# A change to a kernel

A Trainium2 kernel in raw Bass. Each change is traced through the code before it is run; then its result is given, and at the end why.

## The inputs

From the reference program:

~~~python
D_MODEL = 1024
BATCH = 1
SEQ = 512
DEPTH = 1
CONV_GROUPS = 8
ATTN_HEADS = 8
HEAD_DIM = D_MODEL // (CONV_GROUPS + ATTN_HEADS)
CONV_WIDTH = CONV_GROUPS * HEAD_DIM
ATTN_WIDTH = ATTN_HEADS * HEAD_DIM
MIX_WIDTH = CONV_WIDTH + ATTN_WIDTH
IN_WIDTH = 3 * CONV_WIDTH + 3 * ATTN_WIDTH
CONV_K = 3
MOBA_BLOCK = 256
MOBA_TOPK = 3
ATTN_Q_CHUNK = 64
PEER_HEADS = 8
PEER_NKEYS = 128
PEER_N_EXPERTS = PEER_NKEYS * PEER_NKEYS
PEER_DKEY = 256
PEER_TOPK = 16
PEER_TOKEN_CHUNK = 128
NORM_EPS = 1e-6
NEG_INF = -1e30
kernel_name = "hybrid_conv_moba_peer_block"
_drawn_inputs = setup_inputs
def setup_inputs(seed: int = 0) -> dict:
    key = jax.random.key(seed)
    ks = jax.random.split(key, 16)
    D = D_MODEL
    def nrm(k, shape, scale):
        return jax.random.normal(k, shape, jnp.float32) * scale
    return {
        "x": nrm(ks[0], (BATCH, SEQ, D), 1.0),
        "c": nrm(ks[1], (BATCH, D), 1.0),
        "ada_w": nrm(ks[2], (DEPTH, D, 6 * D), 0.5 * D ** -0.5),
        "ada_b": nrm(ks[3], (DEPTH, 6 * D), 0.02),
        "mix_pre_gain": 1.0 + nrm(ks[4], (DEPTH, D), 0.02),
        "mix_post_gain": 1.0 + nrm(ks[5], (DEPTH, D), 0.02),
        "w_in": nrm(ks[6], (DEPTH, D, IN_WIDTH), D ** -0.5),
        "conv_w": nrm(ks[7], (DEPTH, CONV_K, CONV_WIDTH), CONV_K ** -0.5),
        "group_gain": 1.0 + nrm(ks[8], (DEPTH, MIX_WIDTH), 0.02),
        "w_out": nrm(ks[9], (DEPTH, MIX_WIDTH, D), MIX_WIDTH ** -0.5),
        "ffn_pre_gain": 1.0 + nrm(ks[10], (DEPTH, D), 0.02),
        "ffn_post_gain": 1.0 + nrm(ks[11], (DEPTH, D), 0.02),
        "peer_wq": nrm(ks[12], (DEPTH, D, PEER_HEADS * PEER_DKEY), D ** -0.5),
        "peer_keys": nrm(ks[13], (DEPTH, PEER_HEADS, 2, PEER_NKEYS, PEER_DKEY // 2), (PEER_DKEY // 2) ** -0.5),
        "peer_u": nrm(ks[14], (DEPTH, PEER_N_EXPERTS, D), D ** -0.5),
        "peer_v": nrm(ks[15], (DEPTH, PEER_N_EXPERTS, D), D ** -0.5),
    }
def setup_inputs(seed=0):
    import zlib
    import numpy as np
    out = dict(_drawn_inputs(seed))
    spreads = {}
    factors = {}
    for name, (base, spread) in spreads.items():
        noise = np.random.default_rng([zlib.crc32(name.encode()), seed]).standard_normal(out[name].shape)
        drawn = base * np.exp(spread * noise) if base else spread * noise
        out[name] = __import__('jax').numpy.asarray(drawn.astype(out[name].dtype))
    for name, factor in factors.items():
        out[name] = (out[name] * factor).astype(out[name].dtype)
    return out
~~~

## The kernel

This version passes the check below. Parts that the changes do not touch are left out, as marked.

~~~python
from contextlib import ExitStack
import numpy as np
import concourse.bass as bass
from concourse import mybir
from concourse.alu_op_type import AluOpType as ALU
ACT = mybir.ActivationFunctionType
F32 = mybir.dt.float32
F16 = mybir.dt.float16
BF16 = mybir.dt.bfloat16
U32 = mybir.dt.uint32
AX = mybir.AxisListType
P = 128
D = 1024
T = 512
KC = D // P
TT = T // P
HD = 64
NCONV = 4
NHEAD = 8
PH = 8
NK = 128
K16 = 16
NE = NK
EPS = 1e-6
NEG = -1e30
LOG_EXP_TABLES = 6
W_SCALE = 256.0
G_SCALE = 64.0
UNSCALE = 1.0 / W_SCALE
Y_UNSCALE = 1.0 / (W_SCALE * G_SCALE)
PG1, PG1P, PGG, PG2, PG2P, PB, PCW = 0, 8, 16, 24, 32, 40, 88
NPAR = 88 + 3 * NCONV
SH1, SC1, GT1, SH2, SC2, GT2 = (8 * j for j in range(6))
WIN_ORDER = list(range(12, 24)) + [t for j in range(NCONV) for t in (4 + j, 8 + j, j)]
NORM_ORDER = (0, 4, 1, 5, 2, 6, 7, 3)
SUM_STEP = (10, 12, 19, 21, 28, 29, 37, 38)
STEPS = SUM_STEP[-1] + 4
PAIRS = [("ada", 2 * j) for j in range(8)]
# ... lines 39 to 45 left out
STAT_MIX = 2 * KC
STAT2 = 2 * KC + 1
SLOTS = 4
RING = 4
SPLIT0 = {"win": 0, "wout": 24, "wq": 32, "u": 48, "v": 48 + NE}
PAIR_AT = {p: n for n, p in enumerate(PAIRS)}
ADA_SEEN = {}
# ... lines 53 to 57 left out
UNITS = TT * PH
GTOK = 8
GCH = T // GTOK
G0 = UNITS + 8
GBLK = 64
NV_S0 = SPLIT0["v"]
class Chain:
    def __init__(self, eng, sem):
        self.eng, self.sem, self.base, self.n = eng, sem, 0, 0
    def mark(self, ins):
        self.n += 1
        ins.then_inc(self.sem, 1)
        return self.n
    def settle(self, n=None):
        self.eng.wait_ge(self.sem, self.base + (self.n if n is None else n))
    def link(self, ins):
        self.mark(ins)
        self.settle()
    def enter(self, it, steps):
        self.start, self.base, self.n = self.n, it * steps + self.n, 0
    def leave(self, steps, times):
        assert self.n == steps, (self.n, steps)
        self.base, self.n = 0, self.start + steps * times
def build(nc, xT, c_row, par, ada, win, wout, wq, keys, u, v, out):
    a_dram = nc.dram_tensor("act_spill", (NE, P, T), F32, kind="Internal").ap()
    g_dram = nc.dram_tensor("gate_spill", (T // GBLK, P, NK, GBLK), F32, kind="Internal").ap()
    with ExitStack() as ctx:
        def sb(name, shape, dt=F32):
            return ctx.enter_context(nc.sbuf_tensor(name, shape, dt))
        def sem(name):
            return ctx.enter_context(nc.semaphore(name))
        bank = [ctx.enter_context(nc.psum_tensor(f"bank{b}", [P, 512], F32)) for b in range(8)]
# ... lines 90 to 95 left out
        y_sb = sb("y_sb", [P, KC, T])
        big = sb("big", [P, 16384])
        par_sb = sb("par_sb", [P, NPAR])
# ... lines 99 to 116 left out
        def carve(at, shape):
            n = int(np.prod(shape))
            v_ = big[:, at:at + n]
            names = " ".join(f"a{j}" for j in range(len(shape)))
            if len(shape) > 1:
                v_ = v_.rearrange(f"p ({names}) -> p {names}", **{f"a{j}": s for j, s in enumerate(shape)})
            return v_, at + n
        x_rstd, _ = carve(0, (KC, T))
        mix_out, _ = carve(0, (KC, T))
# ... lines 126 to 130 left out
        gcT, at = carve(at, (2, T))
        conv_in, at = carve(at, (4, T + 2))
        probs, at = carve(at, (2, T))
        probsT, at = carve(at, (2, T))
# ... lines 135 to 146 left out
        assert at <= 16384
        y16 = y_sb[:, :, :].rearrange("p a b -> p (a b)").bitcast(F16).rearrange("p (a b) -> p a b", a=KC)
        y_hi, y_lo = y16[:, :, 0:T], y16[:, :, T:2 * T]
        negmax = sb("negmax", [P, 2])
# ... lines 151 to 162 left out
        onehot16 = sb("onehot16", [P, 2, 2, 256])
        sel_i = y_sb[:, 6:8, :]
        sel_v = sb("sel_v", [P, UNITS * K16])
        sel_sum = sb("sel_sum", [P, UNITS])
# ... lines 167 to 169 left out
        scal = sb("scal", [P, 2, 4, GTOK])
        oh = y_sb[:, :, :].rearrange("p a b -> p (a b)").bitcast(F16)
        oh_b = oh[:, 0:2048].rearrange("p (r t n) -> p r t n", r=2, t=GTOK)
        oh_h = oh[:, 2048:4096].rearrange("p (r t n) -> p r t n", r=2, t=GTOK)
# ... lines 174 to 179 left out
        s_hi = sem("hi_ready")
        s_lo = sem("lo_ready")
        s_tile = sem("tile_done")
        s_evac = [sem(f"tile_evacuated{j}") for j in range(2)]
        s_c = sem("c_in")
        s_silu = sem("silu_ready")
# ... lines 186 to 188 left out
        s_stat = sem("squares_summed")
        s_sqd = sem("square_to_add_ready")
        s_sqadd = sem("squares_added")
        s_gsum = sem("group_sum_copied")
# ... lines 193 to 242 left out
        PRIMED = 1
        TWO_FREE = 2
        block = ctx.enter_context(nc.Block())
        def apart(eng):
            eng.sem_inc(s_apart, 1)
        def landed(eng, kind, i):
            p = PAIR_AT[(kind, i - i % 2)]
            eng.wait_ge(s_stage[p % SLOTS], 16 * (p // SLOTS + 1))
            return stage[:, p % SLOTS, i % 2, :]
        def landed8(eng, pair0, it, j):
            eng.wait_ge(s_stage[j // 2 % SLOTS], it * 16 + 16 * (pair0 // SLOTS + j // 8 + 1))
            return stage[:, j // 2 % SLOTS, j % 2, :]
        @block.sync
        def _(sp):
            sp.dma_start(par_sb[:, :], par).then_inc(s_par, 16)
            sp.dma_start(silu_c, c_row.to_broadcast([P, D])).then_inc(s_c, 16)
            sp.dma_start(x_sb[:, :, :], xT).then_inc(s_x, 16)
            src = {"ada": ada, "win": win, "wout": wout}
            def load_pair(slot, chunks):
                sp.dma_start(stage[:, slot, :, :], chunks.rearrange("n p f -> p n f")).then_inc(s_stage[slot], 16)
            def freed(p):
                kind, i = PAIRS[p]
                if kind == "ada":
                    sp.wait_ge(s_ada, ADA_SEEN[p])
                else:
                    sp.wait_ge(s_lo, SPLIT0[kind] + i + 2)
# ... lines 269 to 276 left out
            def load_next(w, row, s0, s):
                sp.wait_ge(s_lo, s0 + 2 * s + 2)
                load_pair(s, w[bass.ds(row + 2 * s, 2)])
# ... lines 280 to 283 left out
            def spill_a(c, j):
                sp.wait_ge(s_gelu, c + 1)
                sp.dma_start(a_dram[bass.ds(c, 1)].rearrange("n p t -> p (n t)"),
                             a_out[:, j, :]).then_inc(s_aout[j], 16)
            def group(it, after, row):
                for half in range(2):
                    for s in (2 * half, 2 * half + 1):
                        load_next(after, row, it * 8 + SPLIT0["u"], s)
                    for j in range(4):
                        spill_a(it * 8 + 4 * half + j, j)
            def store_gates(blk, b):
                for r in range(2):
                    sp.wait_ge(s_gev[r], blk * 8 + 8 + PRIMED)
                sp.dma_start(g_dram[bass.ds(blk, 1)].rearrange("n p i t -> p (n i t)"),
                             gate_buf[:, b, :, :].rearrange("p i t -> p (i t)")).then_inc(s_gout[b], 16)
# ... lines 299 to 306 left out
            def load_ag(c, j):
                sp.dma_start(a_in[:, j, :], a_dram[bass.ds(c, 1)].rearrange("n p t -> p (n t)")
                             ).then_inc(s_agin[j], 16)
                sp.dma_start(g_in[:, j, :].rearrange("p (b t) -> p b t", b=T // GBLK),
                             g_dram[:, :, bass.ds(c, 1), :].rearrange("b p i t -> p b (i t)")
                             ).then_inc(s_agin[j], 16)
            def v_group(it, last):
                for half in range(2):
                    if not last:
                        for s in (2 * half, 2 * half + 1):
                            load_next(v, it * 8 + 8, it * 8 + SPLIT0["v"], s)
                    if not (last and half):
                        for j in range(4):
                            sp.wait_ge(s_w32, it * 8 + 4 * half + j + 1)
                            load_ag(it * 8 + 4 * half + 4 + j, j)
# ... lines 322 to 337 left out
        def _(pool):
# ... lines 339 to 353 left out
            ch.link(pool.iota(iota16[:, :], pattern=[[1, K16]], base=0, channel_multiplier=0,
                              allow_small_or_imprecise_dtypes=True))
            pool.memset(conv_in[:, :, 0:2], 0.0).then_inc(s_const, 1)
            pool.wait_ge(s_x, 16)
            pool.wait_ge(s_rstd, 1)
            for kc in range(KC):
                pool.tensor_tensor(out=x_rstd[:, kc, :], in0=x_sb[:, kc, :], in1=rstd[:, 0, :], op=ALU.mult
                                   ).then_inc(s_xr, 1)
            for m, y in enumerate(NORM_ORDER):
                if y < NCONV:
                    i = 12 + 3 * y + 2
                    pool.wait_ge(s_evac[i % 2], i // 2 + 1)
                else:
                    pool.wait_ge(s_ya, y - NCONV + 1)
                pool.wait_ge(s_stat, KC + m - 1)
                pool.tensor_tensor(out=sq[:, m % 2, :], in0=y_sb[:, y, :], in1=y_sb[:, y, :], op=ALU.mult
                                   ).then_inc(s_sq, 1)
            for kc in range(1, KC, 2):
                pool.wait_ge(s_res, kc + 1)
                pool.tensor_tensor(out=x_sb[:, kc, :], in0=x_sb[:, kc, :], in1=tmp[:, 1, :], op=ALU.add
                                   ).then_inc(s_x1[1], 1)
            pool.sem_inc(s_seli, TWO_FREE)
            key_rows = all_i[:, :, :, :].rearrange("p t h k -> p (t h) k")
            steps = 2 * 4
            with pool.Fori(0, UNITS // 2) as it:
                ch.enter(it, steps)
                for r in range(2):
                    pool.wait_ge(s_rank, it * 2 + r + 1)
                    hot = onehot16[:, r, :, :].rearrange("p h (k a) -> p h k a", k=K16)
                    ch.link(pool.tensor_tensor(
                        out=hot, in0=hot,
                        in1=key_rows[:, bass.ds(it * 4 + 2 * r, 2), :].unsqueeze(2).to_broadcast([P, 2, K16, K16]),
                        op=ALU.mult))
                    for w in (8, 4, 2):
                        ch.link(pool.tensor_tensor(out=hot[:, :, :, 0:w], in0=hot[:, :, :, 0:w],
                                                   in1=hot[:, :, :, w:2 * w], op=ALU.add))
                    pool.tensor_tensor(out=sel_i[:, :, bass.ds(it * (2 * K16) + K16 * r, K16)].unsqueeze(3),
                                       in0=hot[:, :, :, 0:1], in1=hot[:, :, :, 1:2], op=ALU.add
                                       ).then_inc(s_seli, 1)
            ch.leave(steps, UNITS // 2)
            pool.wait_ge(s_idx, 1)
            with pool.Fori(0, GCH // 2) as it:
                for r in range(2):
# ... lines 397 to 402 left out
                    for t in range(GTOK):
                        ins = pool.tensor_scalar(oh_b[:, r, t, :], iota_f[:, :], scal[:, r, 1, t:t + 1], None,
                                                 ALU.is_equal)
                    ins.then_inc(s_ohb, 1)
            for kc in range(1, KC, 2):
                pool.wait_ge(s_fres, kc + 1)
                pool.tensor_tensor(out=y_f[:, kc, :], in0=x_sb[:, kc, :], in1=tmp[:, 1, :], op=ALU.add
                                   ).then_inc(s_fin2[1], 1)
        @block.scalar
        def _(act):
            ch = Chain(act, s_act)
            def hi(s, piece):
                act.activation(w_hi[:, s % RING, :, :].rearrange("p a b -> p (a b)"), piece, ACT.Copy,
                               scale=W_SCALE).then_inc(s_hi, 1)
            def hi_at(s):
                if s < SPLIT0["wq"]:
                    kind = "win" if s < SPLIT0["wout"] else "wout"
                    piece = landed(act, kind, s - SPLIT0[kind])
                else:
                    piece = landed8(act, WQ_PAIR0, 0, s - SPLIT0["wq"])
                if s >= RING:
                    act.wait_ge(s_tile, s - RING + 1)
                hi(s, piece)
            def log_exp_tables():
                act.add_instruction(mybir.InstLoadActFuncSet(
                    name=nc.get_next_instruction_name(), engine=mybir.EngineType.Activation, ins=[], outs=[],
                    act_func_set_id=LOG_EXP_TABLES))
            def square(m, src, scale=1.0):
                if m >= 2:
                    act.wait_ge(s_stat, m - 1)
                return act.activation(sq[:, m % 2, :], src, ACT.Square, scale=scale)
            def square_to_add(norm, i, src, scale=1.0):
                if i >= 2:
                    act.wait_ge(s_sqadd, (KC - 2) * norm + max(1, i - 2))
                elif norm == 0:
                    act.wait_ge(s_stat, 2 * KC)
                return act.activation(sq[:, i % 2, :], src, ACT.Square, scale=scale)
            def inverse_root(r, m, src, width):
                act.wait_ge(s_stat, m + 1)
                if r:
                    act.wait_ge(s_rused, r - 1)
                act.activation(rstd[:, r % 2, :], src, ACT.Ln, bias=eps_sb[:, :],
                               scale=1.0 / width).then_inc(s_log, 1)
                act.wait_ge(s_log, r + 1)
                act.activation(rstd[:, r % 2, :], rstd[:, r % 2, :], ACT.Exp, scale=-0.5).then_inc(s_rstd, 1)
            for r in range(2):
                act.sem_inc(s_gev[r], PRIMED)
            act.wait_ge(s_c, 16)
            act.activation(silu_c, silu_c, ACT.Silu).then_inc(s_silu, 1)
# ... lines 452 to 460 left out
            for kc in range(KC):
                act.wait_ge(s_xr, kc + 1)
                act.activation(act_hi[:, kc, :], x_rstd[:, kc, :], ACT.Identity, bias=mod[:, SH1 + kc:SH1 + kc + 1],
                               scale=amul[:, 0, kc:kc + 1]).then_inc(s_acthi, 1)
                if kc in (3, 6):
                    hi_at(2 + kc // 6)
            for i in range(12):
                act.wait_ge(s_tile, i + 1)
                src = bank[i % 2][:, :]
                if i < 4:
                    ins = act.activation(qT[:, i, :], src, ACT.Copy, scale=UNSCALE * HD ** -0.5)
                elif i < 8:
                    ins = act.activation(kT[:, i - 4, :], src, ACT.Copy, scale=UNSCALE)
                else:
                    if i >= 10:
                        act.wait_ge(s_vtr, i - 9)
                    ins = act.activation(vT[:, i % 2, :], src, ACT.Copy, scale=UNSCALE)
                ins.then_inc(s_evac[i % 2], 1)
                hi_at(i + RING)
            for k in range(STEPS):
                if k >= 11 and (k - 11) % 8 == 0 and k < 36:
                    pair = (k - 11) // 8
                    act.wait_ge(s_pv, 8 * pair + 8)
                    act.activation(y_sb[:, NCONV + pair, :], bank[6][:, :], ACT.Copy).then_inc(s_ya, 1)
                if 2 <= k <= UNITS + 1:
                    n, b = k - 2, k % 2
                    w = P * (n % TT + 1)
                    act.wait_ge(s_ptr, n + 1)
                    if n >= 2:
                        act.wait_ge(s_pv, n - 1)
                    act.activation(probsT[:, b, 0:w], bank[4 + b][:, 0:w], ACT.Copy).then_inc(s_pT, 1)
                if k < UNITS:
                    n, b = k, k % 2
                    w = P * (n % TT + 1)
                    act.wait_ge(s_nmax, n + 1)
                    if n >= 2:
                        act.wait_ge(s_ptr, n - 1)
                    act.activation(probs[:, b, 0:w], bank[2 + b][:, 0:w], ACT.Exp, bias=negmax[:, b:b + 1],
                                   accum_out=psum_row[:, b:b + 1]).then_inc(s_exp, 1)
                if k % 3 == 2 and k < 36:
                    i = 12 + k // 3
                    if i % 3 == 0:
                        act.wait_ge(s_tile, i + 1)
                        if i >= 18:
                            act.wait_ge(s_evac[(i - 5) % 2], (i - 5) // 2 + 1)
                        act.activation(gcT[:, i // 3 % 2, :], bank[i % 2][:, :], ACT.Copy,
                                       scale=UNSCALE).then_inc(s_evac[i % 2], 1)
                    hi_at(i + RING)
                for m in range(KC):
                    if k == SUM_STEP[m]:
                        act.wait_ge(s_stat, KC + m + 1)
                        act.wait_ge(s_rused, m // 2 + 1)
                        act.activation(rstd[:, m % 2, :], bank[7][:, :], ACT.Copy).then_inc(s_gsum, 1)
                        if m % 2:
                            act.wait_ge(s_gsum, m + 1)
                            act.activation(rstd[:, :, :], rstd[:, :, :], ACT.Ln, bias=eps_sb[:, :], scale=1.0 / HD
                                           ).then_inc(s_log, 1)
                            act.wait_ge(s_log, m // 2 + 2)
                            act.activation(rstd[:, :, :], rstd[:, :, :], ACT.Exp, scale=-0.5).then_inc(s_rstd, 1)
                    if m % 2 and k == SUM_STEP[m] + 2:
                        for n in (m - 1, m):
                            act.wait_ge(s_act32, n + 1)
                            act.activation(y_hi[:, NORM_ORDER[n], :], tmp[:, n % 2, :], ACT.Copy
                                           ).then_inc(s_acthi, 1)
            for i in range(KC):
                act.wait_ge(s_tile, 24 + i + 1)
                act.activation(mix_out[:, i, :], bank[i % 2][:, :], ACT.Copy, scale=UNSCALE)
                square_to_add(0, i, bank[i % 2][:, :], UNSCALE).then_inc(s_evac[i % 2], 1)
                act.wait_ge(s_evac[i % 2], (24 + i) // 2 + 1)
                act.sem_inc(s_sqd, 1)
                hi_at(24 + i + RING)
            inverse_root(5, STAT_MIX, bank[5][:, :], D)
            for kc in range(KC):
                act.wait_ge(s_x1[kc % 2], kc // 2 + 1)
                square(STAT2 + kc, x_sb[:, kc, :]).then_inc(s_sq, 1)
            inverse_root(6, STAT2 + KC - 1, bank[6][:, :], D)
            for kc in range(KC):
                act.wait_ge(s_act32, KC + kc + 1)
                act.activation(act_hi[:, kc, :], tmp[:, kc % 2, :], ACT.Identity,
                               bias=mod[:, SH2 + kc:SH2 + kc + 1]).then_inc(s_acthi, 1)
            with act.Fori(0, 2) as it:
                for j in range(8):
                    act.wait_ge(s_tile, it * 8 + 32 + j + 1)
                    act.wait_ge(s_ps[j % 2], it * 4 + j // 2 + PRIMED)
                    act.activation(pq[:, j % 2, :], bank[j % 2][:, :], ACT.Copy, scale=UNSCALE
                                   ).then_inc(s_evac[j % 2], 1)
                    hi(32 + j + RING, landed8(act, WQ_PAIR0, it, j + RING))
            def gelu(c, it, j, first=False):
                act.wait_ge(s_tile, c + SPLIT0["u"] + 1)
                if not (first and j < 4):
                    act.wait_ge(s_aout[j % 4], it * 32 + 16 * (j // 4))
                act.activation(a_out[:, j % 4, :], bank[j % 2][:, :], ACT.Gelu_apprx_tanh,
                               scale=UNSCALE).then_inc(s_gelu, 1)
                hi(j, landed8(act, U_PAIR0, it, j + RING))
            for j in range(8):
                gelu(j, 0, j, first=True)
            with act.Fori(1, UNITS // 8) as it:
                for j in range(8):
                    gelu(it * 8 + j, it, j)
            for j in range(8):
                gelu(UNITS + j, UNITS // 8, j)
                if j == 1:
                    act.wait_ge(s_selv, 1)
                    act.activation(sel_v[:, :], sel_v[:, :], ACT.Exp).then_inc(s_selexp, 1)
            def gate_buffers(it, first):
                for b in range(2):
                    if not first:
                        act.wait_ge(s_gout[b], it * 16)
                    for j in range(8):
                        gelu(it * 16 + (G0 + 8 * b + j), it * 2 + (G0 // 8 + b), j)
                        for q in range(2):
                            act.wait_ge(s_gb[j % 2], it * 16 + 8 * b + 2 * (j // 2) + q + 1 + PRIMED)
                            act.activation(gate_buf[:, b, :, GTOK * j + 4 * q:GTOK * j + 4 * q + 4],
                                           bank[2 + 2 * (j % 2) + q][:, :].rearrange("p (t i) -> p i t", t=4),
                                           ACT.Copy).then_inc(s_gev[j % 2], 1)
            gate_buffers(0, True)
            with act.Fori(1, T // GBLK // 2) as it:
# ... lines 578 to 581 left out
            def w_high(c, j):
                act.wait_ge(s_w32, c + 1)
                act.activation(wgt_hi[:, j % 4, :], wgt[:, j % 2, :], ACT.Copy).then_inc(s_whi, 1)
            for j in range(8):
                gelu(NE - 8 + j, NE // 8 - 1, j)
# ... lines 587 to 589 left out
            def v_group(it, last):
                for j in range(8):
                    if not (last and j >= 6):
                        if j < 2:
                            act.wait_ge(s_tile, it * 8 + SPLIT0["v"] + j - 1)
                        w_high(it * 8 + j + 2, j + 2)
                    if not (last and j >= 4):
                        piece = landed8(act, V_PAIR0, it, j + RING)
                        act.wait_ge(s_tile, it * 8 + SPLIT0["v"] + j + 1)
                        hi(j, piece)
# ... lines 600 to 603 left out
            for kc in range(KC):
                act.wait_ge(s_ysum, kc + 1)
                square_to_add(1, kc, y_first[:, :] if kc == 0 else bank[kc][:, :],
                              1.0 if kc == 0 else Y_UNSCALE).then_inc(s_sqd, 1)
            inverse_root(7, STAT2 + KC, bank[0][:, :], D)
        @block.vector
        def _(dve):
            ch = Chain(dve, s_dve)
            def lo(s, ring, piece):
                dve.wait_ge(s_hi, s + 1)
                dve.scalar_tensor_tensor(out=w_lo[:, ring, :, :].rearrange("p a b -> p (a b)"), in0=piece,
                                         scalar=W_SCALE, in1=w_hi[:, ring, :, :].rearrange("p a b -> p (a b)"),
                                         op0=ALU.mult, op1=ALU.subtract).then_inc(s_lo, 1)
            def add_square(norm, i):
                if i == 0:
                    return
                dve.wait_ge(s_sqd, KC * norm + i + 1)
                if i > 1:
                    dve.wait_ge(s_sqadd, (KC - 2) * norm + i - 1)
                dve.tensor_tensor(sq_sum, sq[:, 0, :] if i == 1 else sq_sum, sq[:, i % 2, :], ALU.add
                                  ).then_inc(s_sq if i == KC - 1 else s_sqadd, 1)
            def lo_at(s):
                if s < SPLIT0["wq"]:
                    kind = "win" if s < SPLIT0["wout"] else "wout"
                    piece = landed(dve, kind, s - SPLIT0[kind])
                else:
                    piece = landed8(dve, WQ_PAIR0, 0, s - SPLIT0["wq"])
                lo(s, s % RING, piece)
            def ada_column(i):
                w = landed(dve, "ada", i)
                dve.tensor_tensor_reduce(out=w, in0=w, in1=silu_c, scale=1.0, scalar=0.0, op0=ALU.mult,
                                         op1=ALU.add, accum_out=mod[:, i:i + 1]).then_inc(s_ada, 1)
            for r in range(2):
                dve.sem_inc(s_psr[r], TWO_FREE)
                dve.sem_inc(s_oha[r], PRIMED)
            dve.wait_ge(s_par, 16)
            dve.wait_ge(s_silu, 1)
            for i in range(16):
                ada_column(i)
            dve.wait_ge(s_ada, 16)
            ch.link(dve.tensor_tensor(mod[:, 0:16], mod[:, 0:16], par_sb[:, PB:PB + 16], ALU.add))
            dve.scalar_tensor_tensor(out=amul[:, 0, :], in0=mod[:, SC1:SC1 + 8], scalar=1.0,
                                     in1=par_sb[:, PG1:PG1 + 8], op0=ALU.add, op1=ALU.mult).then_inc(s_mod, 1)
            dve.wait_ge(s_mod, 1)
            for kc in range(KC):
# ... lines 649 to 651 left out
                ch.link(dve.tensor_scalar(tmp[:, kc % 2, :], x_rstd[:, kc, :], amul[:, 0, kc:kc + 1],
                                          mod[:, SH1 + kc:SH1 + kc + 1], ALU.mult, ALU.add))
                dve.wait_ge(s_acthi, kc + 1)
                dve.tensor_tensor(act_lo[:, kc, :], tmp[:, kc % 2, :], act_hi[:, kc, :], ALU.subtract
                                  ).then_inc(s_actlo, 1)
            dve.sem_inc(s_rused, 1)
            for s in range(RING):
                lo_at(s)
            ada_column(16)
            ada_column(17)
            for i in range(12):
                lo_at(i + RING)
                if i % 2:
                    ada_column(16 + i + 1)
                    ada_column(16 + i + 2)
                if i >= 9:
                    dve.wait_ge(s_vtr, i - 8)
                    dve.tensor_copy(v_tok[:, :, P * (i - 9):P * (i - 8)],
                                    bank[4 + (i - 9) % 2][:, :].rearrange("p (a b) -> p a b", a=TT)
                                    ).then_inc(s_vtok, 1)
            dve.wait_ge(s_vtr, 4)
            dve.tensor_copy(v_tok[:, :, 3 * P:4 * P], bank[5][:, :].rearrange("p (a b) -> p a b", a=TT)
                            ).then_inc(s_vtok, 1)
            dve.wait_ge(s_const, 1)
            for k in range(STEPS):
                if 1 <= k <= UNITS:
                    n, b = k - 1, (k - 1) % 2
                    w = P * (n % TT + 1)
                    dve.wait_ge(s_exp, n + 1)
                    if n >= 2:
                        dve.wait_ge(s_norm, n - 1)
                    ch.link(dve.reciprocal(rrow[:, b:b + 1], psum_row[:, b:b + 1]))
                    dve.tensor_scalar(probs[:, b, 0:w], probs[:, b, 0:w], rrow[:, b:b + 1], None, ALU.mult
                                      ).then_inc(s_norm, 1)
                if k < UNITS:
                    n, b = k, k % 2
                    w = P * (n % TT + 1)
                    dve.wait_ge(s_score, n + 1)
                    if n >= 2:
                        dve.wait_ge(s_exp, n - 1)
                    dve.tensor_reduce(negmax[:, b:b + 1], bank[2 + b][:, 0:w], AX.X, ALU.max,
                                      negate=True).then_inc(s_nmax, 1)
                if k % 3 == 2 and k < 36:
                    i = 12 + k // 3
                    src = bank[i % 2][:, :]
                    j = (i - 12) // 3
                    if i % 3 == 1:
                        dve.wait_ge(s_tile, i + 1)
                        dve.wait_ge(s_evac[(i - 1) % 2], (i - 1) // 2 + 1)
                        dve.scalar_tensor_tensor(out=conv_in[:, j, 2:T + 2], in0=src, scalar=UNSCALE,
                                                 in1=gcT[:, (i - 1) // 3 % 2, :], op0=ALU.mult, op1=ALU.mult
                                                 ).then_inc(s_evac[i % 2], 1)
                        dve.wait_ge(s_evac[i % 2], i // 2 + 1)
                        tap = [par_sb[:, PCW + 3 * j + t:PCW + 3 * j + t + 1] for t in range(3)]
                        ch.link(dve.tensor_scalar(y_sb[:, j, :], conv_in[:, j, 0:T], tap[0], None, ALU.mult))
                        for t in (1, 2):
                            ch.link(dve.scalar_tensor_tensor(out=y_sb[:, j, :], in0=conv_in[:, j, t:T + t],
                                                             scalar=tap[t], in1=y_sb[:, j, :],
                                                             op0=ALU.mult, op1=ALU.add))
                    if i % 3 == 2:
                        dve.wait_ge(s_tile, i + 1)
                        dve.scalar_tensor_tensor(out=y_sb[:, j, :], in0=src, scalar=UNSCALE, in1=y_sb[:, j, :],
                                                 op0=ALU.mult, op1=ALU.mult).then_inc(s_evac[i % 2], 1)
                    lo_at(i + RING)
                for m in range(1, KC, 2):
                    if k == SUM_STEP[m] + 1:
                        dve.wait_ge(s_rstd, m // 2 + 2)
                        for n in (m - 1, m):
                            y = NORM_ORDER[n]
                            if n >= 2:
                                dve.wait_ge(s_actlo, KC + n - 1)
                            dve.scalar_tensor_tensor(out=tmp[:, n % 2, :], in0=y_sb[:, y, :],
                                                     scalar=par_sb[:, PGG + y:PGG + y + 1], in1=rstd[:, n % 2, :],
                                                     op0=ALU.mult, op1=ALU.mult).then_inc(s_act32, 1)
                    if k == SUM_STEP[m] + 3:
                        for n in (m - 1, m):
                            y = NORM_ORDER[n]
                            dve.wait_ge(s_acthi, KC + n + 1)
                            dve.tensor_tensor(y_lo[:, y, :], tmp[:, n % 2, :], y_hi[:, y, :], ALU.subtract
                                              ).then_inc(s_actlo, 1)
                        dve.sem_inc(s_rused, 1)
                if k % 6 == 5 and k < 36:
                    i = 12 + k // 3
                    ada_column(16 + i + 1)
                    ada_column(16 + i + 2)
            for i in range(KC):
                add_square(0, i)
                lo_at(24 + i + RING)
                if i % 2 and i < 7:
                    ada_column(40 + i + 1)
                    ada_column(40 + i + 2)
                if i == 5:
                    dve.wait_ge(s_ada, 48)
                    ch.link(dve.tensor_tensor(mod[:, 16:48], mod[:, 16:48], par_sb[:, PB + 16:PB + 48], ALU.add))
                    dve.tensor_tensor(gmul[:, 0, :], mod[:, GT1:GT1 + 8], par_sb[:, PG1P:PG1P + 8], ALU.mult)
                    ch.link(dve.tensor_tensor(gmul[:, 1, :], mod[:, GT2:GT2 + 8], par_sb[:, PG2P:PG2P + 8], ALU.mult))
                    dve.tensor_scalar(gmul[:, 1, :], gmul[:, 1, :], Y_UNSCALE, None, ALU.mult)
                    ch.link(dve.scalar_tensor_tensor(out=amul[:, 1, :], in0=mod[:, SC2:SC2 + 8], scalar=1.0,
                                                     in1=par_sb[:, PG2:PG2 + 8], op0=ALU.add, op1=ALU.mult))
            dve.wait_ge(s_rstd, 6)
            dve.wait_ge(s_actlo, 2 * KC)
            for kc in range(KC):
                if kc >= 2:
                    dve.wait_ge(s_x1[kc % 2], kc // 2)
                dve.scalar_tensor_tensor(out=tmp[:, kc % 2, :], in0=mix_out[:, kc, :],
                                         scalar=gmul[:, 0, kc:kc + 1], in1=rstd[:, 1, :],
                                         op0=ALU.mult, op1=ALU.mult).then_inc(s_res, 1)
                if kc % 2 == 0:
                    dve.wait_ge(s_res, kc + 1)
                    dve.tensor_tensor(x_sb[:, kc, :], x_sb[:, kc, :], tmp[:, 0, :], ALU.add).then_inc(s_x1[0], 1)
            dve.wait_ge(s_res, KC)
            dve.sem_inc(s_rused, 1)
            dve.wait_ge(s_x1[0], KC // 2)
            dve.wait_ge(s_x1[1], KC // 2)
            dve.wait_ge(s_rstd, 7)
            for kc in range(KC + 1):
                if kc < KC:
                    if kc >= 2:
                        dve.wait_ge(s_actlo, 2 * KC + kc - 1)
                    dve.scalar_tensor_tensor(out=tmp[:, kc % 2, :], in0=x_sb[:, kc, :], scalar=amul[:, 1, kc:kc + 1],
                                             in1=rstd[:, 0, :], op0=ALU.mult, op1=ALU.mult).then_inc(s_act32, 1)
                if kc:
                    dve.wait_ge(s_acthi, 2 * KC + kc)
                    dve.scalar_tensor_tensor(out=act_lo[:, kc - 1, :], in0=tmp[:, (kc - 1) % 2, :],
                                             scalar=mod[:, SH2 + kc - 1:SH2 + kc], in1=act_hi[:, kc - 1, :],
                                             op0=ALU.add, op1=ALU.subtract).then_inc(s_actlo, 1)
            dve.wait_ge(s_act32, 2 * KC)
            dve.sem_inc(s_rused, 1)
            def top16(groups, vals, idx, srcs, works, after_max=None, before_last=None):
                def step(put, seen=None):
                    marks = []
                    for g, qs in enumerate(groups):
                        if seen is not None:
                            ch.settle(seen[g])
                        apart(dve)
                        for q in qs:
                            ins = put(q)
                        marks.append(ch.mark(ins))
                    return marks
                seen = step(lambda q: dve.max(vals[q][:, 0:8], srcs[q]))
                if after_max is not None:
                    after_max()
                seen = step(lambda q: dve.max_index(idx[q][:, 0:8], vals[q][:, 0:8], srcs[q]), seen)
                seen = step(lambda q: dve.match_replace(out=works[q], in_to_replace=vals[q][:, 0:8],
                                                        in_values=srcs[q], imm_value=-3.0e38))
                seen = step(lambda q: dve.max(vals[q][:, 8:16], works[q]), seen)
                if before_last is not None:
                    before_last()
                step(lambda q: dve.max_index(idx[q][:, 8:16], vals[q][:, 8:16], works[q]), seen)
            steps = 8 * (5 * 2 + 1)
            with dve.Fori(0, 2) as it:
                ch.enter(it, steps)
                def keep(j):
                    ch.settle()
                    dve.tensor_copy(all_v[:, :, bass.ds(it * 8 + j, 1), :].rearrange("p t h k -> p t (h k)"),
                                    top_v[:, j % 2, :, :])
                    ch.mark(dve.tensor_copy(
                        all_i[:, :, bass.ds(it * 8 + j, 1), :].rearrange("p t h k -> p t (h k)"),
                        top_i[:, j % 2, :, :]))
                for j in range(8):
# ... lines 812 to 814 left out
                    top16(((0, 1), (2, 3)), [top_v[:, r, q, :] for q in range(TT)],
                          [top_i[:, r, q, :] for q in range(TT)],
                          [src[:, NK * q:NK * q + NK] for q in range(TT)], [work1[:, q, :] for q in range(TT)],
                          after_max=(lambda: keep(j - 1)) if j else None,
                          before_last=lambda: lo(it * 8 + 32 + j + RING, j % RING,
                                                 landed8(dve, WQ_PAIR0, it, j + RING)))
                    dve.sem_inc(s_psr[r], 1)
                keep(7)
                ch.settle()
            ch.leave(steps, 2)
            rows = all_v[:, :, :, :].rearrange("p t h k -> p (t h) k")
            def u_lo(it, j):
                lo(it * 8 + SPLIT0["u"] + j + RING, j % RING, landed8(dve, U_PAIR0, it, j + RING))
            def unit(it, j):
                r = j % 2
                ch.link(dve.tensor_tensor(
                    cand[:, :].rearrange("p (a b) -> p a b", a=K16),
                    rows[:, bass.ds(it * 16 + 2 * j, 1), :].rearrange("p a k -> p k a").to_broadcast([P, K16, K16]),
                    rows[:, bass.ds(it * 16 + 2 * j + 1, 1), :].to_broadcast([P, K16, K16]), ALU.add))
                top16(((0,),), [best_v], [best_p], [cand[:, :]], [cand2[:, :]],
                      before_last=(lambda: u_lo(it, j - 1)) if j else None)
                ch.settle()
                dve.tensor_copy(sel_v[:, bass.ds(it * 128 + K16 * j, K16)], best_v[:, :])
                dve.tensor_scalar(rank[:, r, 0, :], best_p[:, :], 4, None, ALU.logical_shift_right)
                ch.link(dve.tensor_scalar(rank[:, r, 1, :], best_p[:, :], 15, None, ALU.bitwise_and))
                dve.wait_ge(s_seli, it * 8 + j - 1 + TWO_FREE)
                dve.tensor_tensor(onehot16[:, r, :, :].rearrange("p h (k a) -> p (h k) a", a=K16),
# ... lines 842 to 857 left out
            for j in range(8):
                if j == 2:
                    dve.wait_ge(s_selexp, 1)
                    ch.link(dve.tensor_reduce(sel_sum[:, :], sv, AX.X, ALU.add))
                    ch.link(dve.reciprocal(sel_sum[:, :], sel_sum[:, :]))
                    dve.scalar_tensor_tensor(out=sv, in0=sv, scalar=G_SCALE,
                                             in1=sel_sum[:, :].unsqueeze(2).to_broadcast([P, UNITS, K16]),
                                             op0=ALU.mult, op1=ALU.mult).then_inc(s_gate, 1)
                if j < 7:
                    u_lo(g, j)
# ... lines 868 to 875 left out
            with dve.Fori(0, GCH // 8) as it:
                for j in range(8):
# ... lines 878 to 880 left out
                    for t in range(GTOK):
                        for q, rows_ in ((2, oh_h), (3, oh_l)):
                            ins = dve.tensor_scalar(rows_[:, r, t, :], iota_f[:, :], scal[:, r, 0, t:t + 1],
                                                    scal[:, r, q, t:t + 1], ALU.is_equal, ALU.mult)
                    ins.then_inc(s_oha[r], 1)
                    lo(it * 8 + SPLIT0["u"] + G0 + j - 1 + RING, (j - 1) % RING,
# ... lines 887 to 891 left out
            def weigh(c, it, j):
                dve.wait_ge(s_agin[j % 4], it * 64 + 32 * (j // 4 + 1))
                if j >= 2:
                    dve.wait_ge(s_wlo, c - 1)
                dve.tensor_tensor(wgt[:, j % 2, :], a_in[:, j % 4, :], g_in[:, j % 4, :], ALU.mult
                                  ).then_inc(s_w32, 1)
                dve.wait_ge(s_whi, c + 1)
                dve.tensor_tensor(wgt_lo[:, j % 4, :], wgt[:, j % 2, :], wgt_hi[:, j % 4, :], ALU.subtract
                                  ).then_inc(s_wlo, 1)
            def v_group(it, last):
                for j in range(8):
                    if not (last and j >= 6):
                        weigh(it * 8 + j + 2, it, j + 2)
                    if not (last and j >= 4):
                        lo(it * 8 + SPLIT0["v"] + j + RING, j % RING, landed8(dve, V_PAIR0, it, j + RING))
            for j in range(8):
# ... lines 908 to 913 left out
            dve.wait_ge(s_ysum, 1)
            dve.tensor_scalar(y_first, bank[0][:, :], Y_UNSCALE, None, ALU.mult).then_inc(s_fin0, 1)
            for kc in range(KC):
                add_square(1, kc)
            dve.wait_ge(s_rstd, 8)
            for kc in range(KC):
                if kc >= 2:
                    dve.wait_ge(s_fin2[kc % 2], kc // 2)
                if kc == 0:
                    ch.link(dve.tensor_scalar(gmul[:, 0, 0:1], gmul[:, 1, 0:1], 1.0 / Y_UNSCALE, None, ALU.mult))
                dve.scalar_tensor_tensor(out=tmp[:, kc % 2, :], in0=y_first if kc == 0 else bank[kc][:, :],
                                         scalar=gmul[:, 0, 0:1] if kc == 0 else gmul[:, 1, kc:kc + 1],
                                         in1=rstd[:, 1, :], op0=ALU.mult, op1=ALU.mult).then_inc(s_fres, 1)
                if kc % 2 == 0:
                    dve.wait_ge(s_fres, kc + 1)
                    dve.tensor_tensor(y_f[:, kc, :], x_sb[:, kc, :], tmp[:, 0, :], ALU.add).then_inc(s_fin2[0], 1)
        @block.tensor
        def _(pe):
            def stat(m, kc, n, lhs, dst):
                pe.wait_ge(s_sq, m + 1)
                pe.matmul(dst[:, :], lhs[:, :], sq[:, m % 2, :], start=(kc == 0), stop=(kc == n - 1)
                          ).then_inc(s_stat, 1)
            def stat_sum(m, dst):
                pe.wait_ge(s_sq, m + 1)
                pe.matmul(dst[:, :], ones[:, :], sq_sum, start=True, stop=True).then_inc(s_stat, 1)
            def part(s, ring, p, dst, rhs=(act_hi, act_lo), order=range(KC)):
                if p == 0:
                    pe.wait_ge(s_hi, s + 1)
                if p == 2:
                    pe.wait_ge(s_lo, s + 1)
                w = w_lo if p == 2 else w_hi
                a = rhs[p == 1]
                for n, kc in enumerate(order):
                    ins = pe.matmul(dst[:, :], w[:, ring, kc, :], a[:, kc, :], start=(p == 0 and n == 0),
                                    stop=(p == 2 and n == KC - 1))
                if p == 2:
                    ins.then_inc(s_tile, 1)
            def tile(s, ring, dst, **more):
                for p in range(3):
                    part(s, ring, p, dst, **more)
            def tile_at(s, **more):
                pe.wait_ge(s_evac[s % 2], s // 2)
                tile(s, s % RING, bank[s % 2], **more)
            def first_two(s, ready, rhs=(act_hi, act_lo), order=range(KC), early=0):
                dst = [bank[s % 2], bank[(s + 1) % 2]]
                for i in range(2):
                    if s:
                        pe.wait_ge(s_evac[(s + i) % 2], (s + i) // 2)
                    pe.wait_ge(s_hi, s + i + 1)
                def low(which):
                    for i in range(2):
                        pe.wait_ge(s_lo, s + i + 1)
                        for kc in which:
                            ins = pe.matmul(dst[i][:, :], w_lo[:, (s + i) % RING, kc, :], rhs[0][:, kc, :],
                                            start=False, stop=(kc == order[-1]))
                        if which[-1] == order[-1]:
                            ins.then_inc(s_tile, 1)
                for n, kc in enumerate(order):
                    for p, there in enumerate((s_acthi, s_actlo)):
                        pe.wait_ge(there, ready + n + 1)
                        for i in range(2):
                            pe.matmul(dst[i][:, :], w_hi[:, (s + i) % RING, kc, :], rhs[p][:, kc, :],
                                      start=(p == 0 and n == 0), stop=False)
                    if n == early - 1:
                        low(order[:early])
                low(order[early:])
            for r in range(2):
                pe.sem_inc(s_ps[r], PRIMED)
                pe.sem_inc(s_gb[r], PRIMED)
            pe.wait_ge(s_const, 1)
            for kc in range(KC):
                stat(kc, kc, KC, ones, bank[6])
            def v_transpose(j):
                pe.wait_ge(s_evac[j % 2], 4 + j // 2 + 1)
                if j >= 2:
                    pe.wait_ge(s_vtok, j - 1)
                for kt in range(TT):
                    ins = pe.transpose(bank[4 + j % 2][:, P * kt:P * kt + P], vT[:, j % 2, P * kt:P * kt + P],
                                       ident[:, :])
                ins.then_inc(s_vtr, 1)
# ... lines 994 to 998 left out
            def scores(n):
                h, qt, b = 2 * (n // 8) + n % 8 // 4, n % 4, n % 2
                r0 = HD * (h % 2)
                if n >= 2:
                    pe.wait_ge(s_exp, n - 1)
                dst = bank[2 + b]
                pe.matmul(dst[:, 0:P * (qt + 1)], qT[r0:r0 + HD, h // 2, P * qt:P * qt + P],
                          kT[r0:r0 + HD, h // 2, 0:P * (qt + 1)], start=True, stop=False)
                pe.matmul(dst[:, P * qt:P * qt + P], ident_bf[:, :], mask_bf[:, :], start=False, stop=True
                          ).then_inc(s_score, 1)
            def transposes(n):
                qt, b = n % 4, n % 2
                pe.wait_ge(s_norm, n + 1)
                if n >= 2:
                    pe.wait_ge(s_pT, n - 1)
                for kt in range(qt + 1):
                    ins = pe.transpose(bank[4 + b][:, P * kt:P * kt + P], probs[:, b, P * kt:P * kt + P],
                                       ident[:, :])
                ins.then_inc(s_ptr, 1)
            def values(n):
                h, qt, b = 2 * (n // 8) + n % 8 // 4, n % 4, n % 2
                r0 = HD * (h % 2)
                pe.wait_ge(s_pT, n + 1)
                if n % 8 == 0 and n:
                    pe.wait_ge(s_ya, n // 8)
                for kt in range(qt + 1):
                    ins = pe.matmul(bank[6][r0:r0 + HD, P * qt:P * qt + P], v_tok[:, kt, HD * h:HD * h + HD],
                                    probsT[:, b, P * kt:P * kt + P], start=(kt == 0), stop=(kt == qt))
                ins.then_inc(s_pv, 1)
            for k in range(STEPS):
                i = 12 + k // 3
                if k < 36:
                    if k % 3 == 0:
                        pe.wait_ge(s_evac[i % 2], i // 2)
                    part(i, i % RING, k % 3, bank[i % 2])
                if k == 0:
# ... lines 1035 to 1055 left out
            def peer_scores(it, j):
                pe.wait_ge(s_evac[j % 2], it * 4 + 16 + j // 2 + 1)
                pe.wait_ge(s_psr[j % 2], it * 4 + j // 2 - 1 + TWO_FREE)
                for tt in range(TT):
                    ins = pe.matmul(bank[2 + j % 4][:, NK * tt:NK * tt + NK], pq[:, j % 2, P * tt:P * tt + P],
                                    keys_sb[:, bass.ds(it * 8 + j, 1), :].rearrange("p a n -> p (a n)"),
                                    start=True, stop=True)
                ins.then_inc(s_ps[j % 2], 1)
            def peer_tile(it, j):
                pe.wait_ge(s_evac[j % 2], it * 4 + 16 + j // 2)
                tile(it * 8 + 32 + j, j % RING, bank[j % 2])
                if j:
                    peer_scores(it, j - 1)
# ... lines 1069 to 1077 left out
            for b in range(2):
                pe.wait_ge(s_evac[b], 24)
            def expert_tile(it, j):
                if j >= 2:
                    pe.wait_ge(s_gelu, it * 8 + j - 1)
                else:
                    pe.wait_ge(s_hi, it * 8 + SPLIT0["u"] + j + 3)
                tile(it * 8 + SPLIT0["u"] + j, j % RING, bank[j % 2])
# ... lines 1086 to 1122 left out
            def v_ready(it, j):
                pe.wait_ge(s_hi, it * 8 + SPLIT0["v"] + j + 1)
                pe.wait_ge(s_lo, it * 8 + SPLIT0["v"] + j + 1)
                pe.wait_ge(s_whi, it * 8 + j + 1)
                pe.wait_ge(s_wlo, it * 8 + j + 1)
            def v_bank(j, dt, first=False, last=False):
                for w, a in ((w_hi, wgt_hi), (w_hi, wgt_lo), (w_lo, wgt_hi)):
                    ins = pe.matmul(bank[dt][:, :], w[:, j % RING, dt, :], a[:, j % 4, :],
                                    start=(first and a is wgt_hi and w is w_hi), stop=(last and w is w_lo))
                return ins
            def v_tile(it, j):
                v_ready(it, j)
                for dt in range(KC):
                    ins = v_bank(j, dt)
                ins.then_inc(s_tile, 1)
# ... lines 1138 to 1157 left out
def tiles(w):
    k, n = w.shape
    return np.ascontiguousarray(w.reshape(k // P, P, n // P, P).transpose(2, 1, 0, 3)).reshape(n // P, P, k)
def columns(vec):
    return vec.reshape(-1, P).T
def kernel(**inputs):
# ... lines 1164 to 1183 left out
    args = [nc.dram_tensor(name, a.shape, mybir.dt.from_np(a.dtype), kind="ExternalInput").ap()
            for name, a in arrays.items()]
    out = nc.dram_tensor("outT", (P, KC, T), F32, kind="ExternalOutput").ap()
# ... lines 1187 to 1191 left out
~~~

## The check

Each version is built for the chip and then run in the instruction-level simulator with its race detector on. The run must end, and the outputs must be finite and agree with the reference within bounds. A version can fail by a data race, a semaphore race, a deadlock, NaN or inf, wrong values, a read of memory that it has not written, or a refusal by the build. The simulator fills memory that was never written with NaN and refuses most reads of bytes that still belong to an earlier tile.

## Change 1, to the kernel above

~~~diff
--- before.py
+++ after.py
@@ -524,10 +524,10 @@
                                            ).then_inc(s_acthi, 1)
             for i in range(KC):
                 act.wait_ge(s_tile, 24 + i + 1)
+                square_to_add(0, i, bank[i % 2][:, :], UNSCALE).then_inc(s_sqd, 1)
                 act.activation(mix_out[:, i, :], bank[i % 2][:, :], ACT.Copy, scale=UNSCALE)
-                square_to_add(0, i, bank[i % 2][:, :], UNSCALE).then_inc(s_evac[i % 2], 1)
-                act.wait_ge(s_evac[i % 2], (24 + i) // 2 + 1)
-                act.sem_inc(s_sqd, 1)
+                act.wait_ge(s_sqd, i + 1)
+                act.sem_inc(s_evac[i % 2], 1)
                 hi_at(24 + i + RING)
             inverse_root(5, STAT_MIX, bank[5][:, :], D)
             for kc in range(KC):
@@ -701,18 +701,22 @@
                         dve.scalar_tensor_tensor(out=conv_in[:, j, 2:T + 2], in0=src, scalar=UNSCALE,
                                                  in1=gcT[:, (i - 1) // 3 % 2, :], op0=ALU.mult, op1=ALU.mult
                                                  ).then_inc(s_evac[i % 2], 1)
-                        dve.wait_ge(s_evac[i % 2], i // 2 + 1)
-                        tap = [par_sb[:, PCW + 3 * j + t:PCW + 3 * j + t + 1] for t in range(3)]
-                        ch.link(dve.tensor_scalar(y_sb[:, j, :], conv_in[:, j, 0:T], tap[0], None, ALU.mult))
-                        for t in (1, 2):
-                            ch.link(dve.scalar_tensor_tensor(out=y_sb[:, j, :], in0=conv_in[:, j, t:T + t],
-                                                             scalar=tap[t], in1=y_sb[:, j, :],
-                                                             op0=ALU.mult, op1=ALU.add))
                     if i % 3 == 2:
                         dve.wait_ge(s_tile, i + 1)
                         dve.scalar_tensor_tensor(out=y_sb[:, j, :], in0=src, scalar=UNSCALE, in1=y_sb[:, j, :],
                                                  op0=ALU.mult, op1=ALU.mult).then_inc(s_evac[i % 2], 1)
                     lo_at(i + RING)
+                if k < 36 and k % 9 in (6, 7):
+                    j = k // 9
+                    i = 12 + 3 * j + 1
+                    tap = [par_sb[:, PCW + 3 * j + t:PCW + 3 * j + t + 1] for t in range(3)]
+                    if k % 9 == 6:
+                        dve.wait_ge(s_evac[i % 2], i // 2 + 1)
+                        ch.link(dve.tensor_scalar(y_sb[:, j, :], conv_in[:, j, 0:T], tap[0], None, ALU.mult))
+                    t = k % 9 - 5
+                    ch.link(dve.scalar_tensor_tensor(out=y_sb[:, j, :], in0=conv_in[:, j, t:T + t],
+                                                     scalar=tap[t], in1=y_sb[:, j, :],
+                                                     op0=ALU.mult, op1=ALU.add))
                 for m in range(1, KC, 2):
                     if k == SUM_STEP[m] + 1:
                         dve.wait_ge(s_rstd, m // 2 + 2)
@@ -730,10 +734,8 @@
                             dve.tensor_tensor(y_lo[:, y, :], tmp[:, n % 2, :], y_hi[:, y, :], ALU.subtract
                                               ).then_inc(s_actlo, 1)
                         dve.sem_inc(s_rused, 1)
-                if k % 6 == 5 and k < 36:
-                    i = 12 + k // 3
-                    ada_column(16 + i + 1)
-                    ada_column(16 + i + 2)
+                if k >= 6 and k % 6 < 2 and k < 38:
+                    ada_column(16 + 12 + 2 * (k // 6) + k % 6)
             for i in range(KC):
                 add_square(0, i)
                 lo_at(24 + i + RING)
~~~

### Trace

1. Hunks in order.
   - Scalar, `for i in range(KC)` over tiles 24..31: the square now comes first and carries `s_sqd`. The Copy to `mix_out[:, i, :]` follows with no increment. Then come `act.wait_ge(s_sqd, i + 1)` and `act.sem_inc(s_evac[i % 2], 1)`. Banks 0 and 1, `sq`, `mix_out`, `s_sqd` and `s_evac` are touched.
   - Vector, conv: the three taps leave step k = 9j+5. Taps 0 and 1 go to k % 9 == 6 and tap 2 to k % 9 == 7. They touch `conv_in`, `y_sb[:, j]`, `s_dve` and the wait on `s_evac[i % 2]`.
   - Vector, ada: the two columns per six steps move from k % 6 == 5 to k % 6 of 0 and 1. They touch `stage`, `mod` and `s_ada`.

2. Scalar hunk, semaphore counts. Old code: Copy, then the square incrementing `s_evac`, a wait for that, then `sem_inc(s_sqd)`. New code for i = 0: after `s_tile` >= 25 the square waits `s_stat` >= 16, writes `sq[:, 0]` and takes `s_sqd` to 1. The wait for 1 passes and `s_evac[0]` goes from 12 to 13. For i = 7, `s_sqd` reaches 8 and `s_evac[1]` reaches 16. The totals match what `add_square` (KC * norm + i + 1) and the PE side expect. In norm 1, `square_to_add(1, kc, ...)` continues `s_sqd` from 8 to 16. The counts are right.

3. Who still reads the bank when `s_evac` rises? Both the square and the Copy read `bank[i % 2]`. The only completion waited for is `s_sqd` >= i+1, which comes from the square. The Copy is behind the square on ScalarE and has no semaphore of its own. ScalarE being FIFO makes the Copy finish after the square, so the square's completion says nothing about the Copy.

4. Does `sem_inc` itself cover the Copy? The Trainium skill's PSUM page classes semaphore operations as sequencer instructions, which wait only for earlier instructions to be dispatched, not completed; it warns that such an increment is no completion signal. So at i = 0 `s_evac[0]` can become 13 with the Copy of tile 24 still reading bank 0. The old order did not have this gap: the last bank reader carried `s_evac`, and the earlier Copy was in front of it on a FIFO engine.

5. Who writes bank 0 next? `tile_at(s)` has `pe.wait_ge(s_evac[s % 2], s // 2)`; for tile 26 that is `s_evac[0]` >= 13. Its other conditions are `s_hi` >= 27 and `s_lo` >= 27. The activation for tile 26 is `hi_at(i + RING)` with i = 22, at k = 32; the matching `lo_at` is there too. Both precede the output-projection loop, so neither is behind the Copy of tile 24. The first matmul of tile 26 has start=True and writes bank 0 over all 512 columns.

6. Could another path order the Copy before that write? The loads of w_hi after i = 0 are `hi_at(28)`, whose increment is behind the Copy, but that one is first needed by tile 28. PE's own order puts tile 25 before tile 26, which takes time but waits on nothing after the Copy. The PE lines that issue tiles 26..31 are left out (1035 to 1055). `tile_at` and `s_evac` are the only visible protection of these banks, and nothing printed suggests an additional wait.

7. A middle trip, i = 3: Copy of tile 27 reads bank 1 and `s_evac[1]` rises to 14 after the square alone. Tile 29 needs `s_evac[1]` >= 14, and `s_hi` >= 30 from `hi_at(29)` at i = 1. That increment precedes the Copy at i = 3. The same gap is open. Last, i = 7: tile 33's bank 1 waits for `s_evac[1]` >= 16. Its activations come after `inverse_root(5)`, whose increments lie behind the Copy, so the gap there is closed by the second norm's `s_acthi` chain. The open cases are tiles 26 to 31.

8. Other readers in this hunk. `mix_out` is read by DVE after `s_rstd` >= 6; the Ln and Exp of `inverse_root(5, ...)` carry increments and sit behind all eight Copies on a FIFO engine, so that read is ordered. `sq[:, i % 2]` reuse still waits `s_sqadd` >= max(1, i - 2), and DVE still waits `s_sqd`. Both hold.

9. Conv hunk. For j = 0: gcT is written at k = 2, `conv_in` at k = 5 (i = 13), taps 0 and 1 at k = 6, tap 2 at k = 7, the final multiply at k = 8 (i = 14). For j = 3: k = 29, 32, 33, 34, 35. `i = 12 + 3 * j + 1` gives 13 and 22, the same wait `i // 2 + 1` as before. `t = k % 9 - 5` gives 1 then 2. Each op is linked, so the multiply at k = 9j+8 reads settled `y_sb`. Can a later increment meet the `s_evac` wait instead? Tile i+2 is computed only after PE waits for tile i's evacuation, so no.

10. Ada hunk. k = 6, 7 give columns 30, 31; k = 18, 19 give 34, 35; k = 36, 37 give 40, 41. The old k = 5 and k = 35 gave 30, 31 and 40, 41. The order relative to every `lo_at` is unchanged, since the next `lo_at` after k = 5 is at k = 8, and after k = 35 it is tile 28 in the next loop. Could ScalarE stall on a slot while DVE waits for it? ScalarE's next `landed` is at k = 8, whereas DVE at k = 6 and 7 needs only `s_exp` up to n = 6, issued by k = 6. No cycle forms.

11. Weighing. The conv and ada moves trace clean. The scalar hunk frees PSUM banks 0 and 1 on the square's completion while the Copy that now follows it is unordered with PE's next start=True matmul. The gap exists in the ordering on every schedule, first between the Copy of tile 24 and tile 26 in bank 0. A race detector is expected to report it rather than the comparison. The forecast is a data race on a PSUM bank.

Verdict before the run: it fails with a data race (chance of passing: 5 in 100).

### Result

The version failed with a data race.

~~~text
PsumBankConflict: PSUM bank conflict (core 0): PE WRITE(bank0) and the earlier Activation READ(bank0) both use PSUM bank 0, partitions 0-31, and nothing orders them: the earlier instruction is Activation instruction #157 and engine PE is only synchronized with Activation instructions through #156.
Prior Instruction I-1487 : ACT Activation out=[dt.float32@big_set:[[16384, 128], [1, 512]]] in=[dt.float32@bank0_set:[[512, 128], [1, 512]], 0, 0.00390625, 0] func=ActivationFunctionType.Copy 
Current Instruction I-6002 :  PE Matmult wait:S[hi_ready]>=27 out=[dt.float32@bank0_set:[[512, 128], [1, 512]]] in=[dt.float16@y_sb_set:[[8192, 128], [1, 512]], dt.float16@w_hi_set+2048:[[4096, 128], [1, 128]]] start_tensor_calc=True stop_tensor_calc=False tile_size=(128, 128) tile_position=(0, 0) 
~~~

## Trying a fix

Steps 3 to 5 found it. Activation #157, I-1487, is the unmarked Copy out of bank0; #156 is likely the square before it. PE's I-6002, with wait hi_ready >= 27, fits tile 26. The repair puts `s_evac` on that Copy.

~~~diff
--- before.py
+++ after.py
@@ -526,7 +526,6 @@
                 act.wait_ge(s_tile, 24 + i + 1)
                 square_to_add(0, i, bank[i % 2][:, :], UNSCALE).then_inc(s_sqd, 1)
-                act.activation(mix_out[:, i, :], bank[i % 2][:, :], ACT.Copy, scale=UNSCALE)
-                act.wait_ge(s_sqd, i + 1)
-                act.sem_inc(s_evac[i % 2], 1)
+                act.activation(mix_out[:, i, :], bank[i % 2][:, :], ACT.Copy, scale=UNSCALE
+                               ).then_inc(s_evac[i % 2], 1)
                 hi_at(24 + i + RING)
             inverse_root(5, STAT_MIX, bank[5][:, :], D)
~~~

The Copy is now the last reader of the bank and its completion raises `s_evac`; the square is in front of it on the same FIFO engine, so both reads are covered. `s_evac` still gains one per tile and `s_sqd` still reaches 8, from the square. Removing the wait loses no needed order, since `sq[:, i % 2]` reuse still waits `s_sqadd` and `mix_out` is read after `s_rstd` >= 6. The remaining risk is a hidden fault in the moved taps or ada columns, whose loading lines are partly left out; their counts trace clean, so a pass is likely. Chance of passing: 93 in 100.

The patched version passed the check.

The run confirms that the increment on the Copy orders both bank reads before PE's next write. The patch cures the fault, and the square still raises `s_sqd` before the Copy. The wait on `s_sqd` is gone, and no part of the change is given up. The moved taps and ada columns passed only together with it, and the patched version was not run on a chip. The printed code shows no other place to mend.

## Why change 1 failed

The PSUM page of the Trainium skill says that an increment attached to an engine instruction fires when that instruction completes. It follows, on a FIFO engine, that the increment which frees a bank must ride on the last reader or on a later compute instruction of the same engine, or come after a wait for that reader's completion or an explicit drain. Before the change the square was the last reader and carried `s_evac`.

A chip can be harmed too: the page says that a TensorE write against a ScalarE read of one bank and quadrant raises an error and mostly spoils the read. Whether other PE work hides the overlap there was not run.

The trace in hindsight. The forecast before the first run was right, by the real cause. Steps 3 to 5 decided it, down to bank 0, tile 26 and `s_hi` >= 27. Step 6 rested on left-out PE lines; the message settles that doubt, since nothing there orders the pair.

Step 10 is false in "DVE at k = 6 and 7 needs only `s_exp` up to n = 6": at k = 7 it also waits for `s_score` >= 8 and `s_norm` >= 5, and at k = 6 for `s_evac[1]` >= 7. Its conclusion stands, as the patched version keeps the moved taps and ada columns and passed.

To carry over. When two ScalarE reads of a PSUM bank are reordered, check that the increment which frees the bank rides on the last reader or on a later ScalarE compute instruction, or comes after a wait for that reader's completion or an explicit drain. A `sem_inc` after a wait for the earlier reader does not cover the later one.
